# Batched product of x with transposed y for 96 heads

A Trainium2 kernel in Tile, and a series of changes to it. Each change is traced through the code, then its result is given.

Twelve DMA loads bring `x` and `y`, 16 heads at a time, into five rotating fp32 slots, and ACT, DVE and Pool cast them to bf16 in `xks` and `ybs`. `mix` places the heads in block-diagonal pairs into the zeroed `xbs`, DVE transposes `xbs` and `ybs` into `xTs` and `yTs`, and PE runs eight matmuls per result into the two PSUM halves in `pms`. Each of the 48 results is copied from PSUM into a slot in two pieces and stored from the SP or ACT queue. The helper `emit` orders everything by hand: it tracks writers and readers, places `wait_ge` only for ticks that an engine does not yet know, and attaches one increment per call to the last instruction issued, 16 for a DMA. At the end Pool waits for every semaphore and clears it, the last store's semaphore after the others.

## The reference

~~~python
import numpy as np
def setup_inputs():
    batch, n_heads, seq_t, seq_s, channels = 8, 12, 512, 512, 64
    return {
        "x": np.random.randn(batch, n_heads, seq_t, channels).astype(np.float32),
        "y": np.random.randn(batch, n_heads, seq_s, channels).astype(np.float32),
    }
def reference(x: np.ndarray, y: np.ndarray) -> np.ndarray:
    return np.einsum('bhtc,bhsc->bhts', x, y).astype(np.float32)
import numpy as _np_drawn
_drawn = setup_inputs
def setup_inputs():
    _np_drawn.random.seed(105514959)
    return _drawn()
~~~

## The kernel

This version passes the check below.

~~~python
from contextlib import ExitStack
import concourse.bass as bass
import concourse.tile as tile
from concourse import bass_utils, mybir
from concourse._compat import with_exitstack
@with_exitstack
def kernel_body(
    ctx: ExitStack,
    tc: tile.TileContext,
    x: bass.AP,
    y: bass.AP,
    out: bass.AP,
):
    nc = tc.nc
    B, H, T, C = x.shape
    _, _, S, _ = y.shape
    P = 128
    G = 16
    Q = P // G
    R = T // Q
    NG = B * H // G
    NH = 2 * NG
    V = G // 4
    K = 8
    E = R // K
    D = 32
    SLOTS = 5
    fp32 = mybir.dt.float32
    bf16 = mybir.dt.bfloat16
    u32 = mybir.dt.uint32
    COPY = mybir.ActivationFunctionType.Copy
    assert C == 2 * D and S == T and R == 2 * D and Q * V == D
    xv = x.rearrange("b h t c -> (b h t c)").rearrange("(g p n) -> g p n", p=P, n=R * C)
    yv = y.rearrange("b h t c -> (b h t c)").rearrange("(g p n) -> g p n", p=P, n=R * C)
    ov = out.rearrange("b h t s -> (b h t s)").rearrange(
        "(o u h q n) -> o h q u n", u=2, h=V, q=Q * E, n=K * S
    )
    def buffer(name, width, dtype):
        return nc.alloc_sbuf_tensor(name, [P, width], dtype)[:, :]
    slots = [buffer(f"slot{i}", K * S, fp32) for i in range(SLOTS)]
    xks = [buffer(f"xk{i}", R * C, bf16) for i in range(NG - 1)]
    ybs = [[buffer(f"yb{h}{i}", R // 2 * D, u32) for i in range(NG - 1 + h)] for h in range(2)]
    xbs = [buffer(f"xb{half}", K * E * D, u32) for half in range(2)]
    xTs = [buffer(f"xT{i}", K * D * E, u32) for i in range(2)]
    yTs = [buffer(f"yT{i}", D * R // 2, u32) for i in range(2)]
    pms = [nc.alloc_psum_tensor(f"pm{i}", [P, 4, S], fp32)[:, :, :] for i in range(2)]
    engines = {"act": nc.scalar, "dve": nc.vector, "pool": nc.gpsimd, "pe": nc.tensor, "sp": nc.sync}
    sems, ticks, known, snaps, writer, readers = {}, {}, {e: {} for e in engines}, {}, {}, {}
    def need(name, points):
        best = {}
        for p, v in points:
            if known[name].get(p, 0) < v:
                best[p] = max(best.get(p, 0), v)
        for p, v in list(best.items()):
            if any(snaps[q, w].get(p, 0) >= v for q, w in best.items() if q != p):
                del best[p]
        for p, v in best.items():
            engines[name].wait_ge(sems[p], v)
            known[name][p] = v
            for q, w in snaps[p, v].items():
                known[name][q] = max(known[name].get(q, 0), w)
    def emit(name, make, reads=(), writes=(), dma=None):
        points = [writer[r] for r in (*reads, *writes) if r in writer]
        points += [v for w in writes for v in readers.get(w, ())]
        if name == "pool" and name in ticks:
            points.append((name, ticks[name]))
        need(name, points)
        p, step = (name, 1) if dma is None else (f"dma{dma}", 16)
        if p not in sems:
            sems[p] = nc.alloc_semaphore(p)
        make().then_inc(sems[p], step)
        at = (p, ticks.get(p, 0) + step)
        ticks[p] = at[1]
        snaps[at] = {**known[name], p: at[1]}
        if dma is None:
            snaps[at][name] = at[1]
        for r in reads:
            readers.setdefault(r, []).append(at)
        for w in writes:
            writer[w], readers[w] = at, []
    made_slots, loaded, later, late = [], {}, [], (V * NH - V - 1, V * NH - 1)
    in_front = ["dve", "pool", "dve", "act"]
    def copy(name, dst, src, reads, writes):
        emit(
            name,
            lambda: nc.scalar.activation(dst, src, COPY)
            if name == "act"
            else engines[name].tensor_copy(dst, src),
            reads,
            writes,
        )
    def both(i):
        return [("slot", i, 0), ("slot", i, 1)]
    def slot():
        made_slots.append(len(made_slots) % SLOTS)
        return made_slots[-1]
    def load(n):
        i = loaded[n] = slot()
        emit(
            "sp",
            lambda: nc.sync.dma_start(slots[i], (yv if n % 2 else xv)[n // 2]),
            writes=both(i),
            dma=i,
        )
    def compress(n):
        i = loaded.pop(n)
        g = n // 2
        if n % 2 == 0:
            xk = g % (NG - 1)
            copy("act", xks[xk], slots[i], both(i), [("xk", xk)])
            return
        ys = slots[i].rearrange("p (r c) -> p r c", c=C)
        for half in range(2):
            b = g % (NG - 1 + half)
            yv2 = ybs[half][b].bitcast(bf16).rearrange("p (j c w) -> p j w c", j=R // 2, w=2)
            for ch in range(2):
                copy(
                    in_front[2 * half + ch],
                    yv2[ch * 64:(ch + 1) * 64],
                    ys[half * 64:(half + 1) * 64, :, ch * D:(ch + 1) * D].rearrange(
                        "p (j w) c -> p j w c", w=2
                    ),
                    both(i),
                    [("yb", half, b, ch)],
                )
    def mix(i, name, part):
        g, half = divmod(i, 2)
        ch, u = divmod(part, 2)
        lo = half * 64 + u * D
        xk = g % (NG - 1)
        xv2 = xbs[half].bitcast(bf16).rearrange("p (k e c u) -> p k e c u", k=K, e=E, u=2)
        copy(
            name,
            xv2[part * D:(part + 1) * D, :, :, :, u],
            xks[xk].rearrange("p (e k c) -> p k e c", e=E, k=K)[lo:lo + D, :, :, ch * D:(ch + 1) * D],
            [("xk", xk)],
            [("xb", half, part)],
        )
    def transposes(i):
        g, half = divmod(i, 2)
        b = g % (NG - 1 + half)
        emit(
            "dve",
            lambda: nc.vector.transpose(
                xTs[half].rearrange("p (k r e) -> p k e r", k=K, e=E),
                xbs[half].rearrange("p (k e c) -> p k e c", k=K, e=E),
            ),
            [("xb", half, part) for part in range(4)],
            [("xT", half)],
        )
        emit(
            "dve",
            lambda: nc.vector.transpose(
                yTs[half].rearrange("p (r j) -> p j r", r=D),
                ybs[half][b].rearrange("p (j c) -> p j c", c=D),
            ),
            [("yb", half, b, ch) for ch in range(2)],
            [("yT", half)],
        )
    def products(o, k):
        i, h = divmod(o, V)
        xT = xTs[i % 2].bitcast(bf16).rearrange("p (k h m) -> p k h m", k=K, h=V)
        yT = yTs[i % 2].bitcast(bf16)
        for j in range(4):
            last = nc.tensor.matmul(
                pms[k // 4][:, j, :], xT[:, k + j, h, :], yT[:, h * S:(h + 1) * S],
                start=True, stop=True,
            )
        return last
    def by_act(o):
        return o % 3 == 2 or o >= V * NH - V
    def store(o, s):
        i, h = divmod(o, V)
        name = "act" if by_act(o) else "sp"
        emit(
            name,
            lambda: engines[name].dma_start(ov[i, h], slots[s]),
            reads=both(s),
            dma=s,
        )
    def result(o, s):
        ot = slots[s].rearrange("p (r s) -> p r s", s=S)
        for k in range(0, K, 4):
            pm = k // 4
            half = o // V % 2
            emit("pe", lambda: products(o, k), [("xT", half), ("yT", half)], [("pm", pm)])
            copy("dve" if o in late else "act", ot[:, k:k + 4, :], pms[pm], [("pm", pm)], [("slot", s, pm)])
            if k == 0:
                while later:
                    store(*later.pop())
        if by_act(o):
            later.append((o, s))
        else:
            store(o, s)
    def prepare(i):
        if i < NH:
            transposes(i)
        if i + 1 < NH:
            for part in range(4):
                mix(i + 1, "dve", part)
    with tc.tile_critical():
        for n in range(SLOTS):
            load(n)
    tc.close()
    tc.compile()
    for half, name in enumerate(("dve", "pool")):
        emit(
            name,
            lambda: engines[name].memset(xbs[half], 0.0),
            writes=[("xb", half, part) for part in range(4)],
        )
    front = []
    for n in range(2 * NG):
        if n == 11:
            result(3, slot())
        compress(n)
        mix(n // 4, "pool", n % 4)
        if n == 4:
            transposes(0)
        if n < 5:
            load(n + SLOTS)
        elif n in (6, 8):
            load(n // 2 + 7)
        elif n < 10:
            front.append(slot())
        if n > 7 and n < 11:
            result(n - 8, front[n - 8])
        if n == 9:
            transposes(1)
    prepare(2)
    for o in range(V, V * NH):
        result(o, slot())
        if o % V == V - 1:
            prepare(o // V + 2)
    store(*later.pop())
    emit("act", nc.scalar.nop)
    last = f"dma{made_slots[-1]}"
    others = [p for p in sems if p != last]
    need("pool", [(p, ticks[p]) for p in others])
    for p in others:
        nc.gpsimd.sem_clear(sems[p])
    need("pool", [(last, ticks[last])])
    nc.gpsimd.sem_clear(sems[last])
_INS = ['x', 'y']
_OUTS = [((8, 12, 512, 512), 'float32')]
def kernel(**inputs):
    import numpy as _np
    import concourse.bacc as _bacc
    import concourse.tile as _tile
    from concourse import mybir as _mybir
    from concourse.bass_utils import run_bass_kernel_spmd as _run
    nc = _bacc.Bacc("TRN2", target_bir_lowering=False, num_devices=1)
    arrays, args = {}, []
    for name in _INS:
        a = _np.ascontiguousarray(inputs[name])
        if a.dtype.kind in "iu":
            a = a.astype(_np.int64)
        arrays[f"in_{name}_dram"] = a
        args.append(nc.dram_tensor(f"in_{name}_dram", a.shape, _mybir.dt.from_np(a.dtype), kind="ExternalInput").ap())
    for i, (shape, dtype) in enumerate(_OUTS):
        dt = _mybir.dt.from_np(_np.dtype(dtype))
        args.append(nc.dram_tensor(f"out_{i}_dram", shape, dt, kind="ExternalOutput").ap())
    with _tile.TileContext(nc) as tc:
        kernel_body(tc, *args)
    r = _run(nc, [arrays], core_ids=[0])
    got = tuple(r.results[0][f"out_{i}_dram"] for i in range(len(_OUTS)))
    return got[0]
~~~

## The check

Each version is built for the chip and then run in the instruction-level simulator with its race detector on. The run must end, and the outputs must be finite and agree with the reference within bounds. A version can fail by a data race (a PSUM bank conflict among them), a semaphore race, a deadlock, NaN or inf, wrong values, a read of memory that it has not written, or a refusal by the build. The simulator fills memory that was never written with NaN and refuses most reads of bytes that still belong to an earlier tile. Tile gives a tile its slot at its first write; tiles of one tag take their slots in the order in which the code first writes them, while other ready work may be reordered; a deadlock over slots is found when the kernel is built.

## Change 1, to the kernel above

This one passes the check and is taken as given; some later changes start from it.

~~~diff
--- before.py
+++ after.py
@@ -45,8 +45,9 @@
     yTs = [buffer(f"yT{i}", D * R // 2, u32) for i in range(2)]
     pms = [nc.alloc_psum_tensor(f"pm{i}", [P, 4, S], fp32)[:, :, :] for i in range(2)]
     engines = {"act": nc.scalar, "dve": nc.vector, "pool": nc.gpsimd, "pe": nc.tensor, "sp": nc.sync}
-    sems, ticks, known, snaps, writer, readers = {}, {}, {e: {} for e in engines}, {}, {}, {}
-    def need(name, points):
+    sems, ticks, snaps, writer, readers = {}, {}, {}, {}, {}
+    known, own = {e: {} for e in engines}, {e: {} for e in engines}
+    def need(name, points, told=True):
         best = {}
         for p, v in points:
             if known[name].get(p, 0) < v:
~~~

## Change 2, to the kernel above

~~~diff
--- before.py
+++ after.py
@@ -199,48 +199,42 @@
             for part in range(4):
                 mix(i + 1, "dve", part)
     with tc.tile_critical():
-        for n in range(SLOTS):
-            load(n)
-    tc.close()
-    tc.compile()
-    for half, name in enumerate(("dve", "pool")):
-        emit(
-            name,
-            lambda: engines[name].memset(xbs[half], 0.0),
-            writes=[("xb", half, part) for part in range(4)],
-        )
-    front = []
-    for n in range(2 * NG):
-        if n == 11:
-            result(3, slot())
-        compress(n)
-        mix(n // 4, "pool", n % 4)
-        if n == 4:
-            transposes(0)
-        if n < 5:
-            load(n + SLOTS)
-        elif n in (6, 8):
-            load(n // 2 + 7)
-        elif n < 10:
-            front.append(slot())
-        if n > 7 and n < 11:
-            result(n - 8, front[n - 8])
-        if n == 9:
-            transposes(1)
-    prepare(2)
-    for o in range(V, V * NH):
-        result(o, slot())
-        if o % V == V - 1:
-            prepare(o // V + 2)
-    store(*later.pop())
-    emit("act", nc.scalar.nop)
-    last = f"dma{made_slots[-1]}"
-    others = [p for p in sems if p != last]
-    need("pool", [(p, ticks[p]) for p in others])
-    for p in others:
-        nc.gpsimd.sem_clear(sems[p])
-    need("pool", [(last, ticks[last])])
-    nc.gpsimd.sem_clear(sems[last])
+        load(0)
+        for half, name in enumerate(("dve", "pool")):
+            emit(
+                name,
+                lambda: engines[name].memset(xbs[half], 0.0),
+                writes=[("xb", half, part) for part in range(4)],
+            )
+        need("sp", [("pool", 1)])
+        for g in range(1, SLOTS):
+            load(g)
+        front = []
+        for n in range(2 * NG):
+            if n == 11:
+                result(3, slot())
+            compress(n)
+            mix(n // 4, "pool", n % 4)
+            if n == 4:
+                transposes(0)
+            if n < 5:
+                load(n + SLOTS)
+            elif n in (6, 8):
+                load(n // 2 + 7)
+            elif n < 10:
+                front.append(slot())
+            if n > 7 and n < 11:
+                result(n - 8, front[n - 8])
+            if n == 9:
+                transposes(1)
+        prepare(2)
+        for o in range(V, V * NH):
+            result(o, slot())
+            if o % V == V - 1:
+                prepare(o // V + 2)
+        store(*later.pop())
+        for i, name in enumerate(("dve", "pool", "dve", "pe", "act")):
+            need(name, [(f"dma{i}", ticks[f"dma{i}"])])
 _INS = ['x', 'y']
 _OUTS = [((8, 12, 512, 512), 'float32')]
 def kernel(**inputs):
~~~

The change moves the whole program into `tc.tile_critical()`, drops `tc.close()`, `tc.compile()` and the `sem_clear` calls, holds later loads behind the Pool memset, and ends with waits on the DMA semaphores. Two things are to be checked: whether the five closing `need` calls leave no store in flight, and whether the semaphores may end the kernel uncleared when taken from `nc.alloc_semaphore`.

Slots follow `len(made_slots) % SLOTS`. Twelve loads and 48 results make 60 uses, 12 per slot, so each of `dma0` to `dma4` ends at 12 × 16 = 192. Between two DMAs of one slot stand copies that wait for the first and are waited for by the second, so a count never serves two DMAs in flight. The Trainium skill's page "DMA: Bandwidth & Descriptors" says that the full count means all data has landed. Results 43 to 47 are the last users of slots 0 to 4, and the closing calls ask for 192 on each: DVE for `dma0` and `dma2`, Pool for `dma1`, PE for `dma3`, ACT for `dma4`. No store stays in flight.

With the `sem_clear` lines gone, every remaining update is a `then_inc` of 1 or 16. Counts only rise during the single run, so no wait that was met can turn false again. The check names no fault for a count that is left above zero at the end. The added `need("sp", [("pool", 1)])` waits for Pool's memset, which has no earlier writer or reader to wait for, so loads 1 to 4 do follow.

Verdict: it passes the check.

Result: the version passed the check.

## Change 3, on top of change 2

~~~diff
--- before.py
+++ after.py
@@ -25,6 +25,7 @@
     E = R // K
     D = 32
     SLOTS = 5
+    W = 2
     fp32 = mybir.dt.float32
     bf16 = mybir.dt.bfloat16
     u32 = mybir.dt.uint32
@@ -32,18 +33,20 @@
     assert C == 2 * D and S == T and R == 2 * D and Q * V == D
     xv = x.rearrange("b h t c -> (b h t c)").rearrange("(g p n) -> g p n", p=P, n=R * C)
     yv = y.rearrange("b h t c -> (b h t c)").rearrange("(g p n) -> g p n", p=P, n=R * C)
+    xw = x.rearrange("b h t c -> (b h t c)").rearrange("(g p n) -> g p n", p=P // W, n=W * R * C)
+    yw = y.rearrange("b h t c -> (b h t c)").rearrange("(g p n) -> g p n", p=P // W, n=W * R * C)
     ov = out.rearrange("b h t s -> (b h t s)").rearrange(
         "(o u h q n) -> o h q u n", u=2, h=V, q=Q * E, n=K * S
     )
-    def buffer(name, width, dtype):
-        return nc.alloc_sbuf_tensor(name, [P, width], dtype)[:, :]
-    slots = [buffer(f"slot{i}", K * S, fp32) for i in range(SLOTS)]
-    xks = [buffer(f"xk{i}", R * C, bf16) for i in range(NG - 1)]
-    ybs = [[buffer(f"yb{h}{i}", R // 2 * D, u32) for i in range(NG - 1 + h)] for h in range(2)]
-    xbs = [buffer(f"xb{half}", K * E * D, u32) for half in range(2)]
-    xTs = [buffer(f"xT{i}", K * D * E, u32) for i in range(2)]
-    yTs = [buffer(f"yT{i}", D * R // 2, u32) for i in range(2)]
-    pms = [nc.alloc_psum_tensor(f"pm{i}", [P, 4, S], fp32)[:, :, :] for i in range(2)]
+    sb = ctx.enter_context(tc.tile_pool(name="sb", bufs=1))
+    ps = ctx.enter_context(tc.tile_pool(name="ps", bufs=1, space=bass.MemoryType.PSUM))
+    slots = [nc.alloc_sbuf_tensor(f"slot{i}", [P, K * S], fp32)[:, :] for i in range(SLOTS)]
+    xks = [sb.tile([P, R, C], bf16, name=f"xk{i}") for i in range(NG - 1)]
+    ybs = [[sb.tile([P, R // 2 * D], u32, name=f"yb{h}{i}") for i in range(NG - 1 + h)] for h in range(2)]
+    xbs = [sb.tile([P, K * E * D], u32, name=f"xb{half}") for half in range(2)]
+    xTs = [sb.tile([P, K * D * E], u32, name=f"xT{i}") for i in range(2)]
+    yTs = [sb.tile([P, D * R // 2], u32, name=f"yT{i}") for i in range(2)]
+    pms = [ps.tile([P, 4, S], fp32, name=f"pm{i}") for i in range(2)]
     engines = {"act": nc.scalar, "dve": nc.vector, "pool": nc.gpsimd, "pe": nc.tensor, "sp": nc.sync}
     sems, ticks, known, snaps, writer, readers = {}, {}, {e: {} for e in engines}, {}, {}, {}
     def need(name, points):
@@ -94,11 +97,30 @@
     def slot():
         made_slots.append(len(made_slots) % SLOTS)
         return made_slots[-1]
+    def place(ap):
+        name = ap.tensor.name
+        return mybir.PhysicalAccessPattern(
+            ap=ap.ap, offset=ap.offset, dtype=ap.dtype, memref=name, memsetref=f"{name}_set"
+        )
+    def read_wide(dst, src):
+        return nc.sync.add_instruction(
+            mybir.InstDMACopy(
+                name=nc.get_next_instruction_name(),
+                engine=nc.sync.engine,
+                ins=[place(src)],
+                outs=[place(dst)],
+                mode="Copy",
+                cce_op=mybir.AluOpType.bypass,
+                queue="qSPDynamicHW",
+            )
+        )
     def load(n):
         i = loaded[n] = slot()
         emit(
             "sp",
-            lambda: nc.sync.dma_start(slots[i], (yv if n % 2 else xv)[n // 2]),
+            lambda: nc.sync.dma_start(slots[i], (yv if n % 2 else xv)[n // 2])
+            if n < 2
+            else read_wide(slots[i], (yw if n % 2 else xw)[n // 2]),
             writes=both(i),
             dma=i,
         )
@@ -107,7 +129,8 @@
         g = n // 2
         if n % 2 == 0:
             xk = g % (NG - 1)
-            copy("act", xks[xk], slots[i], both(i), [("xk", xk)])
+            dst = xks[xk].rearrange("p r c -> p (r c)")
+            copy("act", dst, slots[i], both(i), [("xk", xk)])
             return
         ys = slots[i].rearrange("p (r c) -> p r c", c=C)
         for half in range(2):
@@ -132,7 +155,7 @@
         copy(
             name,
             xv2[part * D:(part + 1) * D, :, :, :, u],
-            xks[xk].rearrange("p (e k c) -> p k e c", e=E, k=K)[lo:lo + D, :, :, ch * D:(ch + 1) * D],
+            xks[xk][lo:lo + D, :, ch * D:(ch + 1) * D].rearrange("p (e k) c -> p k e c", k=K),
             [("xk", xk)],
             [("xb", half, part)],
         )
~~~

The change allocates all working buffers except `slots` from tile pools and issues loads from the third on through `read_wide`, with 64 double-length source rows. Two things are to be checked: whether `read_wide` fills the 128 rows of a slot in the order that `dma_start` did, and whether the new `xks` views in `compress` and `mix` address the same elements as before.

`xv[g]` is 128 rows of 4096 elements and `xw[g]` is 64 rows of 8192, both cut from the same flat order by `(g p n)`. Row r of `xw[g]` is rows 2r and 2r+1 of `xv[g]` end to end, the same 524288 consecutive elements. `place(dst)` keeps the slot's pattern of 128 partitions by 4096, so elements 4096p onward still land in partition p. The copy still goes through `emit`, which waits for `both(i)` first and adds 16 to `dma{i}`. The slots are filled in the old order.

An `xks` tile is [128, 64, 64], and `"p r c -> p (r c)"` gives the old 4096 contiguous elements. The old `mix` view took element (8e + k)·64 + c from `(e k c)`. The new one slices `c` first and splits r by `"p (e k) c -> p k e c"` with `k=K`, so r = 8e + k again, on the same partitions and columns.

The pool tiles carry separate names and need 124 KiB per partition. With 80 KiB of `slots` that is 204 of about 208 KiB usable.

Verdict: it passes the check.

Result: the version passed the check.

## Change 4, on top of change 1

~~~diff
--- before.py
+++ after.py
@@ -56,32 +56,41 @@
             if any(snaps[q, w].get(p, 0) >= v for q, w in best.items() if q != p):
                 del best[p]
         for p, v in best.items():
-            engines[name].wait_ge(sems[p], v)
+            if told:
+                engines[name].wait_ge(sems[p], v)
             known[name][p] = v
             for q, w in snaps[p, v].items():
                 known[name][q] = max(known[name].get(q, 0), w)
-    def emit(name, make, reads=(), writes=(), dma=None):
+    def promise(name, reads, writes):
         points = [writer[r] for r in (*reads, *writes) if r in writer]
         points += [v for w in writes for v in readers.get(w, ())]
         if name == "pool" and name in ticks:
             points.append((name, ticks[name]))
-        need(name, points)
-        p, step = (name, 1) if dma is None else (f"dma{dma}", 16)
-        if p not in sems:
-            sems[p] = nc.alloc_semaphore(p)
-        make().then_inc(sems[p], step)
+        return points
+    def record(name, p, step, reads, writes, queue=False):
         at = (p, ticks.get(p, 0) + step)
         ticks[p] = at[1]
-        snaps[at] = {**known[name], p: at[1]}
-        if dma is None:
-            snaps[at][name] = at[1]
+        if not queue:
+            own[name][p] = at[1]
+        snaps[at] = {**known[name], **own[name], p: at[1]}
         for r in reads:
             readers.setdefault(r, []).append(at)
         for w in writes:
             writer[w], readers[w] = at, []
-    made_slots, loaded, later, late = [], {}, [], (V * NH - V - 1, V * NH - 1)
+    def signal(p):
+        if p not in sems:
+            sems[p] = nc.alloc_semaphore(p)
+        return sems[p]
+    def emit(name, make, reads=(), writes=(), dma=None, by=None, step=1):
+        need(name, promise(name, reads, writes))
+        p = by or name
+        if dma is not None:
+            p, step = f"dma{dma}", 16
+        make().then_inc(signal(p), step)
+        record(name, p, step, reads, writes, dma is not None)
+    made_slots, loaded = [], {}
     in_front = ["dve", "pool", "dve", "act"]
-    def copy(name, dst, src, reads, writes):
+    def copy(name, dst, src, reads, writes, by=None):
         emit(
             name,
             lambda: nc.scalar.activation(dst, src, COPY)
@@ -89,6 +98,7 @@
             else engines[name].tensor_copy(dst, src),
             reads,
             writes,
+            by=by,
         )
     def both(i):
         return [("slot", i, 0), ("slot", i, 1)]
@@ -157,42 +167,47 @@
             ),
             [("yb", half, b, ch) for ch in range(2)],
             [("yT", half)],
-        )
-    def products(o, k):
-        i, h = divmod(o, V)
-        xT = xTs[i % 2].bitcast(bf16).rearrange("p (k h m) -> p k h m", k=K, h=V)
-        yT = yTs[i % 2].bitcast(bf16)
+            by="made",
+            step=V,
+        )
+    def products(half, h, k):
+        xT = xTs[half].bitcast(bf16).rearrange("p (k h m) -> p k h m", k=K, h=V)
+        yT = yTs[half].bitcast(bf16)
         for j in range(4):
             last = nc.tensor.matmul(
                 pms[k // 4][:, j, :], xT[:, k + j, h, :], yT[:, h * S:(h + 1) * S],
                 start=True, stop=True,
             )
         return last
-    def by_act(o):
-        return o % 3 == 2 or o >= V * NH - V
+    def all_products():
+        for p in range(2):
+            nc.tensor.nop().then_inc(signal(f"free{p}"), 1)
+        with nc.Fori(1, V * NH + 1, 2 * V, engines=[nc.tensor.engine]) as first:
+            for half in range(2):
+                for h in range(V):
+                    at = half * V + h
+                    if h == 0:
+                        nc.tensor.wait_ge(sems["made"], first + (half * V + V - 1))
+                    for p in range(2):
+                        nc.tensor.wait_ge(sems[f"free{p}"], first + at)
+                        products(half, h, 4 * p).then_inc(signal("pe"), 1)
     def store(o, s):
         i, h = divmod(o, V)
-        name = "act" if by_act(o) else "sp"
-        emit(
-            name,
-            lambda: engines[name].dma_start(ov[i, h], slots[s]),
-            reads=both(s),
-            dma=s,
-        )
+        emit("sp", lambda: nc.sync.dma_start(ov[i, h], slots[s]), reads=both(s), dma=s)
     def result(o, s):
         ot = slots[s].rearrange("p (r s) -> p r s", s=S)
         for k in range(0, K, 4):
             pm = k // 4
             half = o // V % 2
-            emit("pe", lambda: products(o, k), [("xT", half), ("yT", half)], [("pm", pm)])
-            copy("dve" if o in late else "act", ot[:, k:k + 4, :], pms[pm], [("pm", pm)], [("slot", s, pm)])
-            if k == 0:
-                while later:
-                    store(*later.pop())
-        if by_act(o):
-            later.append((o, s))
-        else:
-            store(o, s)
+            reads, writes = [("xT", half), ("yT", half)], [("pm", pm)]
+            signal("pe")
+            need("pe", promise("pe", reads, writes), told=False)
+            record("pe", "pe", 1, reads, writes)
+            copy(
+                "dve" if o == V * NH - 1 else "act", ot[:, k:k + 4, :], pms[pm],
+                [("pm", pm)], [("slot", s, pm)], by=f"free{pm}",
+            )
+        store(o, s)
     def prepare(i):
         if i < NH:
             transposes(i)
@@ -204,6 +219,8 @@
             load(n)
     tc.close()
     tc.compile()
+    for p in range(2):
+        ticks[f"free{p}"] = 1
     for half, name in enumerate(("dve", "pool")):
         emit(
             name,
@@ -233,8 +250,7 @@
         result(o, slot())
         if o % V == V - 1:
             prepare(o // V + 2)
-    store(*later.pop())
-    emit("act", nc.scalar.nop)
+    all_products()
     last = f"dma{made_slots[-1]}"
     others = [p for p in sems if p != last]
     need("pool", [(p, ticks[p]) for p in others])
~~~

The change issues all matmuls from a `Fori` loop on the tensor engine, counts by `made`, `free0` and `free1`, moves all stores to sync, and drops the closing nop. Two things are to be checked: whether sync has passed its last store's waits before Pool clears their semaphores, and whether the loop's thresholds imply every dependency that `need` records with `told=False`.

Result 47 is copied by DVE with `by=f"free{pm}"`. Each `free` count starts at 1 in `ticks` and takes 48 copies, so both end at 49. The last `store` asks SP for both; the entry of `free1` already lists `free0` at 49 through `own["dve"]`, so one wait remains, SP on `free1` at 49. After it SP issues only that store, whose one increment goes to `dma4`. Result 47 sits in slot 4, so `dma4` is `last` and is absent from `others`.

Pool waits for the counts in `others`, `free1` at 49 among them, and then runs `sem_clear` on them. SP raises none of those counts after its wait. DVE's final increment therefore meets SP's wait and Pool's wait on `free1` alike, and nothing puts Pool's clear behind SP's wait. The wait for `dma4` comes only after the clears. SP may meet a `free1` that is already 0.

The loop's thresholds hold: `made` reaches 4(i+1) with `transposes(i)`, and `free{p}` reaches o+1 with the copy of result o−1. The race over `free1` remains.

Verdict: it fails with a semaphore race.

Result: the version failed with a semaphore race.

~~~text
SemaphoreRace: Pool (I-756) clears semaphore 111:free1 from 49 to 0 and is not ordered after SP (I-635)'s wait for it >= 49, which this update can make false again: on hardware the wait may pass before that, after it, or never.
~~~

## Change 5, on top of change 1

~~~diff
--- before.py
+++ after.py
@@ -56,32 +56,41 @@
             if any(snaps[q, w].get(p, 0) >= v for q, w in best.items() if q != p):
                 del best[p]
         for p, v in best.items():
-            engines[name].wait_ge(sems[p], v)
+            if told:
+                engines[name].wait_ge(sems[p], v)
             known[name][p] = v
             for q, w in snaps[p, v].items():
                 known[name][q] = max(known[name].get(q, 0), w)
-    def emit(name, make, reads=(), writes=(), dma=None):
+    def promise(name, reads, writes):
         points = [writer[r] for r in (*reads, *writes) if r in writer]
         points += [v for w in writes for v in readers.get(w, ())]
         if name == "pool" and name in ticks:
             points.append((name, ticks[name]))
-        need(name, points)
-        p, step = (name, 1) if dma is None else (f"dma{dma}", 16)
-        if p not in sems:
-            sems[p] = nc.alloc_semaphore(p)
-        make().then_inc(sems[p], step)
+        return points
+    def record(name, p, step, reads, writes, queue=False):
         at = (p, ticks.get(p, 0) + step)
         ticks[p] = at[1]
-        snaps[at] = {**known[name], p: at[1]}
-        if dma is None:
-            snaps[at][name] = at[1]
+        if not queue:
+            own[name][p] = at[1]
+        snaps[at] = {**known[name], **own[name], p: at[1]}
         for r in reads:
             readers.setdefault(r, []).append(at)
         for w in writes:
             writer[w], readers[w] = at, []
-    made_slots, loaded, later, late = [], {}, [], (V * NH - V - 1, V * NH - 1)
+    def signal(p):
+        if p not in sems:
+            sems[p] = nc.alloc_semaphore(p)
+        return sems[p]
+    def emit(name, make, reads=(), writes=(), dma=None, by=None, step=1):
+        need(name, promise(name, reads, writes))
+        p = by or name
+        if dma is not None:
+            p, step = f"dma{dma}", 16
+        make().then_inc(signal(p), step)
+        record(name, p, step, reads, writes, dma is not None)
+    made_slots, loaded = [], {}
     in_front = ["dve", "pool", "dve", "act"]
-    def copy(name, dst, src, reads, writes):
+    def copy(name, dst, src, reads, writes, by=None):
         emit(
             name,
             lambda: nc.scalar.activation(dst, src, COPY)
@@ -89,6 +98,7 @@
             else engines[name].tensor_copy(dst, src),
             reads,
             writes,
+            by=by,
         )
     def both(i):
         return [("slot", i, 0), ("slot", i, 1)]
@@ -157,42 +167,47 @@
             ),
             [("yb", half, b, ch) for ch in range(2)],
             [("yT", half)],
-        )
-    def products(o, k):
-        i, h = divmod(o, V)
-        xT = xTs[i % 2].bitcast(bf16).rearrange("p (k h m) -> p k h m", k=K, h=V)
-        yT = yTs[i % 2].bitcast(bf16)
+            by="made",
+            step=V,
+        )
+    def products(half, h, k):
+        xT = xTs[half].bitcast(bf16).rearrange("p (k h m) -> p k h m", k=K, h=V)
+        yT = yTs[half].bitcast(bf16)
         for j in range(4):
             last = nc.tensor.matmul(
                 pms[k // 4][:, j, :], xT[:, k + j, h, :], yT[:, h * S:(h + 1) * S],
                 start=True, stop=True,
             )
         return last
-    def by_act(o):
-        return o % 3 == 2 or o >= V * NH - V
+    def all_products():
+        for p in range(2):
+            nc.tensor.nop().then_inc(signal(f"free{p}"), 1)
+        with nc.Fori(1, V * NH + 1, 2 * V, engines=[nc.tensor.engine]) as first:
+            for half in range(2):
+                for h in range(V):
+                    at = half * V + h
+                    if h == 0:
+                        nc.tensor.wait_ge(sems["made"], first + (half * V + V - 1))
+                    for p in range(2):
+                        nc.tensor.wait_ge(sems[f"free{p}"], first + at)
+                        products(half, h, 4 * p).then_inc(signal("pe"), 1)
     def store(o, s):
         i, h = divmod(o, V)
-        name = "act" if by_act(o) else "sp"
-        emit(
-            name,
-            lambda: engines[name].dma_start(ov[i, h], slots[s]),
-            reads=both(s),
-            dma=s,
-        )
+        emit("sp", lambda: nc.sync.dma_start(ov[i, h], slots[s]), reads=both(s), dma=s)
     def result(o, s):
         ot = slots[s].rearrange("p (r s) -> p r s", s=S)
         for k in range(0, K, 4):
             pm = k // 4
             half = o // V % 2
-            emit("pe", lambda: products(o, k), [("xT", half), ("yT", half)], [("pm", pm)])
-            copy("dve" if o in late else "act", ot[:, k:k + 4, :], pms[pm], [("pm", pm)], [("slot", s, pm)])
-            if k == 0:
-                while later:
-                    store(*later.pop())
-        if by_act(o):
-            later.append((o, s))
-        else:
-            store(o, s)
+            reads, writes = [("xT", half), ("yT", half)], [("pm", pm)]
+            signal("pe")
+            need("pe", promise("pe", reads, writes), told=False)
+            record("pe", "pe", 1, reads, writes)
+            copy(
+                "dve" if o == V * NH - 1 else "act", ot[:, k:k + 4, :], pms[pm],
+                [("pm", pm)], [("slot", s, pm)], by=f"free{pm}",
+            )
+        store(o, s)
     def prepare(i):
         if i < NH:
             transposes(i)
@@ -204,6 +219,8 @@
             load(n)
     tc.close()
     tc.compile()
+    for p in range(2):
+        ticks[f"free{p}"] = 1
     for half, name in enumerate(("dve", "pool")):
         emit(
             name,
@@ -233,8 +250,8 @@
         result(o, slot())
         if o % V == V - 1:
             prepare(o // V + 2)
-    store(*later.pop())
-    emit("act", nc.scalar.nop)
+    emit("sp", nc.sync.nop)
+    all_products()
     last = f"dma{made_slots[-1]}"
     others = [p for p in sems if p != last]
     need("pool", [(p, ticks[p]) for p in others])
~~~

The change issues all matmuls from a `Fori` loop on the tensor engine, counts by `made`, `free0` and `free1`, moves all stores to sync, and closes with a sync nop. Two things are to be checked: whether the loop's thresholds imply every dependency that `need` records with `told=False`, and whether every engine has passed its last wait on a semaphore before Pool clears it.

`first` takes 1, 9, up to 41, so `first + at` is o+1 for result o. `made` grows by 4 per `transposes` call, and the wait at `h == 0` asks for 4(i+1), the value after `transposes(i)`. The increment sits on the second transpose; VectorE's queue is a strict FIFO in the Trainium skill's page "PSUM — Partial Sum Buffer", so the `xT` transpose is done too. `free{p}` gets 1 from PE's nop and 1 per copy, so o+1 means that result o−1 has left `pms[p]`. These cover the reads and the overwrite that `need` recorded, and `pe` rises by 2 per result, as in `ticks`.

SP's last wait is for `free1` at 49, ahead of result 47's store. `emit("sp", nc.sync.nop)` raises `sp` behind it, and `sp` is in `others`, so Pool clears after it. ACT's and DVE's last waits precede their last copies, which Pool covers by `free0` and `free1` at 49. PE's precede `pe` at 96, which DVE's last copy awaited. Every wait is passed before its semaphore is cleared.

Verdict: it passes the check.

Result: the version passed the check.

## Change 6, on top of change 5

~~~diff
--- before.py
+++ after.py
@@ -56,8 +56,7 @@
             if any(snaps[q, w].get(p, 0) >= v for q, w in best.items() if q != p):
                 del best[p]
         for p, v in best.items():
-            if told:
-                engines[name].wait_ge(sems[p], v)
+            engines[name].wait_ge(sems[p], v)
             known[name][p] = v
             for q, w in snaps[p, v].items():
                 known[name][q] = max(known[name].get(q, 0), w)
@@ -88,7 +87,7 @@
             p, step = f"dma{dma}", 16
         make().then_inc(signal(p), step)
         record(name, p, step, reads, writes, dma is not None)
-    made_slots, loaded = [], {}
+    made_slots, loaded, later, late = [], {}, [], (V * NH - V - 1, V * NH - 1)
     in_front = ["dve", "pool", "dve", "act"]
     def copy(name, dst, src, reads, writes, by=None):
         emit(
@@ -191,9 +190,17 @@
                     for p in range(2):
                         nc.tensor.wait_ge(sems[f"free{p}"], first + at)
                         products(half, h, 4 * p).then_inc(signal("pe"), 1)
+    def by_act(o):
+        return o % 3 == 2 or o >= V * NH - V
     def store(o, s):
         i, h = divmod(o, V)
-        emit("sp", lambda: nc.sync.dma_start(ov[i, h], slots[s]), reads=both(s), dma=s)
+        name = "act" if by_act(o) else "sp"
+        emit(
+            name,
+            lambda: engines[name].dma_start(ov[i, h], slots[s]),
+            reads=both(s),
+            dma=s,
+        )
     def result(o, s):
         ot = slots[s].rearrange("p (r s) -> p r s", s=S)
         for k in range(0, K, 4):
@@ -204,10 +211,16 @@
             need("pe", promise("pe", reads, writes), told=False)
             record("pe", "pe", 1, reads, writes)
             copy(
-                "dve" if o == V * NH - 1 else "act", ot[:, k:k + 4, :], pms[pm],
+                "dve" if o in late else "act", ot[:, k:k + 4, :], pms[pm],
                 [("pm", pm)], [("slot", s, pm)], by=f"free{pm}",
             )
-        store(o, s)
+            if k == 0:
+                while later:
+                    store(*later.pop())
+        if by_act(o):
+            later.append((o, s))
+        else:
+            store(o, s)
     def prepare(i):
         if i < NH:
             transposes(i)
@@ -250,7 +263,8 @@
         result(o, slot())
         if o % V == V - 1:
             prepare(o // V + 2)
-    emit("sp", nc.sync.nop)
+    store(*later.pop())
+    emit("act", nc.scalar.nop)
     all_products()
     last = f"dma{made_slots[-1]}"
     others = [p for p in sems if p != last]
~~~

The change makes `need` place its waits whatever `told` says, moves some stores to the scalar queue, and closes with a scalar nop. Two things are to be checked: whether every `wait_ge` placed on `pe` ahead of the `Fori` loop can be met without that loop's products, and whether `snaps` entries for stores queued on `act` list only ticks that have completed.

`result` calls `need("pe", ...)` as each result is emitted, and `all_products()` is called after the last of them. Waits placed by those calls therefore stand in PE's queue ahead of the two nops and the loop. Result 0 places a wait for `made` at 4, which DVE's `transposes(0)` meets without PE. Result 1 at `k == 0` writes `pms[0]`, whose reader is the copy of result 0 with tick 2 on `free0`, so PE now waits for `free0` at 2.

`free0` is 0 at that point. Its first increment is PE's own nop, behind this wait. Its second is ACT's copy of result 0, and that copy waits for `pe` at 1, the first product in the loop, also behind this wait. PE waits for ACT and ACT for PE. DVE stops as well, at `transposes(2)`, which needs `pe` at 8.

A store on `act` may list `free0` one copy too far, but the copy that next takes its slot also waits for a later `pe` tick, so that place holds. The circle over `free0` and `pe` stops the program first.

Verdict: it deadlocks.

Result: the version deadlocked.

~~~text
DeadlockException: Deadlock detected!
simulate(): machine quiescent with 11 timeline(s) still parked — deadlock:
  Core 0: PE waits for ACT, ACT waits for PE.
  The program has branches, so an instruction said to be still to come may never run.
  Core 0: PE is stuck at I-497 (EventSemaphore): free0 (Sem110) is 0 and must be >= 2. ACT I-194 (Activation, kernel.py:95) would add 1, but comes 2 instructions after I-192, where ACT is stuck; 48 more instructions would add to it.
  Core 0: ACT is stuck at I-192 (EventSemaphore, just before kernel.py:95): pe (Sem109) is 0 and must be >= 1. PE I-756 (Matmult, kernel.py:176) would add 1, but comes 60 instructions after I-497, where PE is stuck; 15 more instructions would add to it.
[cut]
~~~

## Change 7, on top of change 5

~~~diff
--- before.py
+++ after.py
@@ -88,7 +88,7 @@
             p, step = f"dma{dma}", 16
         make().then_inc(signal(p), step)
         record(name, p, step, reads, writes, dma is not None)
-    made_slots, loaded = [], {}
+    made_slots, loaded, later, late = [], {}, [], (V * NH - V - 1, V * NH - 1)
     in_front = ["dve", "pool", "dve", "act"]
     def copy(name, dst, src, reads, writes, by=None):
         emit(
@@ -191,9 +191,17 @@
                     for p in range(2):
                         nc.tensor.wait_ge(sems[f"free{p}"], first + at)
                         products(half, h, 4 * p).then_inc(signal("pe"), 1)
+    def by_act(o):
+        return o % 3 == 2 or o >= V * NH - V
     def store(o, s):
         i, h = divmod(o, V)
-        emit("sp", lambda: nc.sync.dma_start(ov[i, h], slots[s]), reads=both(s), dma=s)
+        name = "act" if by_act(o) else "sp"
+        emit(
+            name,
+            lambda: engines[name].dma_start(ov[i, h], slots[s]),
+            reads=both(s),
+            dma=s,
+        )
     def result(o, s):
         ot = slots[s].rearrange("p (r s) -> p r s", s=S)
         for k in range(0, K, 4):
@@ -204,10 +212,16 @@
             need("pe", promise("pe", reads, writes), told=False)
             record("pe", "pe", 1, reads, writes)
             copy(
-                "dve" if o == V * NH - 1 else "act", ot[:, k:k + 4, :], pms[pm],
+                "dve" if o in late else "act", ot[:, k:k + 4, :], pms[pm],
                 [("pm", pm)], [("slot", s, pm)], by=f"free{pm}",
             )
-        store(o, s)
+            if k == 0:
+                while later:
+                    store(*later.pop())
+        if by_act(o):
+            later.append((o, s))
+        else:
+            store(o, s)
     def prepare(i):
         if i < NH:
             transposes(i)
@@ -219,8 +233,6 @@
             load(n)
     tc.close()
     tc.compile()
-    for p in range(2):
-        ticks[f"free{p}"] = 1
     for half, name in enumerate(("dve", "pool")):
         emit(
             name,
@@ -250,8 +262,8 @@
         result(o, slot())
         if o % V == V - 1:
             prepare(o // V + 2)
-    emit("sp", nc.sync.nop)
-    all_products()
+    store(*later.pop())
+    emit("act", nc.scalar.nop)
     last = f"dma{made_slots[-1]}"
     others = [p for p in sems if p != last]
     need("pool", [(p, ticks[p]) for p in others])
~~~

The change moves some stores to the scalar queue, replaces the sync nop with a scalar nop, and removes the `all_products()` call and the initial ticks of `free0` and `free1`. Two things are to be checked: whether every `pe` tick that `result` records has an issued instruction that increments `pe`, and whether the recorded ticks of `free0` and `free1` match their real increments.

`result` emits no matmul itself. It calls `need` with `told=False` and `record("pe", "pe", 1, ...)`, which only counts: two ticks per result, 96 in all. The increments stood in `all_products`, in `products(half, h, 4 * p).then_inc(signal("pe"), 1)`, and the function is now defined but not called. The semaphore `pe` is allocated by `signal("pe")` and stays at 0.

ACT's first copy of result 0 reads `pms[0]`, whose recorded writer is `pe` tick 1, so ACT waits for `pe` at 1 for good. DVE waits for `pe` at 8 in `transposes(2)`, since results 0 to 3 read `xTs[0]`. SP's store of result 0 waits for `free1` at 1, whose first increment would come from a copy that stands behind ACT's wait. Pool waits for `dma0` at 192, where two loads have brought 32 and the ten stores never come.

`free0` and `free1` agree with their records: without the nops and the initial tick of 1, both are 48 copies. The missing products also leave `pms` unwritten, but the wait for `pe` stops ACT before it reads them.

Verdict: it deadlocks.

Result: the version deadlocked.

~~~text
DeadlockException: Deadlock detected!
simulate(): machine quiescent with 10 timeline(s) still parked — deadlock:
  Core 0: DVE is stuck at I-253 (StreamTranspose, kernel.py:155): pe (Sem109) is 0 and must be >= 8. Nothing found on this core adds to it.
  Core 0: ACT is stuck at I-191 (EventSemaphore, just before kernel.py:96): pe (Sem109) is 0 and must be >= 1. Nothing found on this core adds to it.
  Core 0: PL is stuck at I-640 (EventSemaphore, just before kernel.py:271): dma0 (Sem100) is 32 and must be >= 192. ACT I-305 (DMACopy, kernel.py:201) would add 16, but comes 35 instructions after I-191, where ACT is stuck; 9 more instructions would add to it.
[cut]
~~~
